# A change to a kernel

A Trainium2 kernel in Tile. Each change is traced through the code before it is run; then its result is given, and at the end why.

## The inputs

From the reference program:

~~~python
D_MODEL = 2048
BATCH = 1
SEQ = 256
DEPTH = 2
PLE_DIM = 256
N_EVEN = (DEPTH + 1) // 2
N_ODD = DEPTH // 2
CHUNK = 64
CONV_W = 4
EPS = 1e-6
A_DK = 128
A_WIDTH = D_MODEL // 2
A_HEADS = A_WIDTH // A_DK
A_DV = A_WIDTH // A_HEADS
A_QK = A_HEADS * A_DK
B_WIDTH = D_MODEL // 2
B_BLOCK = 128
B_BLOCKS = B_WIDTH // B_BLOCK
LRU_C = 8.0
C_DK = 128
C_DV = 256
C_WIDTH = D_MODEL
C_HEADS = C_WIDTH // C_DV
C_QK = C_HEADS * C_DK
EVEN_IN = 2 * A_QK + 2 * A_WIDTH + 2 * B_WIDTH
EVEN_MIX = A_WIDTH + B_WIDTH
ODD_IN = 2 * C_QK + 3 * C_WIDTH + 2 * C_HEADS
ODD_MIX = C_WIDTH
D_MIX = D_MODEL
SSD_INNER = D_MIX // 2
SSD_HEAD_DIM = 64
SSD_HEADS = SSD_INNER // SSD_HEAD_DIM
SSD_GROUPS = 2
SSD_HEADS_PER_GROUP = SSD_HEADS // SSD_GROUPS
SSD_STATE = 128
SSD_CONV = 4
SSD_CHUNK = 128
SSD_CONV_DIM = SSD_INNER + 2 * SSD_GROUPS * SSD_STATE
DT_MIN = 0.001
DT_MAX = 0.1
MLA_V_HEAD = 128
MLA_HEADS = (D_MIX - SSD_INNER) // MLA_V_HEAD
MLA_NOPE = 128
MLA_ROPE = 64
Q_BLOCK = 128
def setup_inputs(seed=0):
    out = dict(first_inputs(seed))
    for name, value in second_inputs(seed + 1).items():
        if name != "x":
            out[name + "_2"] = value
    return out
def setup_inputs(seed=0):
    import zlib
    import numpy as np
    out = dict(_drawn_inputs(seed))
    spreads = {}
    factors = {'e_norm': 3.027,
     'a_lb_logits': 7.955,
     'a_norm': 4.825,
     'b_b_r': 8.0,
     'b_b_i': 5.205,
     'o_norm': 3.657,
     'c_conv_b': 8.0,
     'c_b_i': 26.386,
     'c_norm': 7.61,
     'ple_norm': 2.953,
     'conv_b_2': 4.54,
     'd_skip_2': 4.789,
     'ssd_norm_g_2': 3.086,
     'q_a_norm_g_2': 8.0,
     'kv_a_norm_g_2': 8.0,
     'mla_q_norm_g_2': 8.0,
     'mla_k_norm_g_2': 8.0,
     'xattn_norm_g_2': 8.0,
     'mem_norm_g_2': 8.0,
     'xq_norm_g_2': 8.0,
     'xk_norm_g_2': 8.0,
     'ffn_norm_g_2': 3.09}
    for name, (base, spread) in spreads.items():
        noise = np.random.default_rng([zlib.crc32(name.encode()), seed]).standard_normal(out[name].shape)
        drawn = base * np.exp(spread * noise) if base else spread * noise
        out[name] = __import__('jax').numpy.asarray(drawn.astype(out[name].dtype))
    for name, factor in factors.items():
        out[name] = (out[name] * factor).astype(out[name].dtype)
    return out
~~~

## The kernel

This version passes the check below. Parts that the changes do not touch are left out, as marked.

~~~python
import heapq
from collections import deque
from contextlib import ExitStack
import numpy as np
import concourse.bass as bass
from concourse import mybir
F32 = mybir.dt.float32
F32R = mybir.dt.float32r
I32 = mybir.dt.int32
U8 = mybir.dt.uint8
AF = mybir.ActivationFunctionType
ALU = mybir.AluOpType
AX = mybir.AxisListType
PSUM = bass.MemoryType.PSUM
T = 256
# ... lines 16 to 48 left out
class Flow:
    def __init__(self):
        self.now, self.n, self.side, self.dense = 0.0, 0, [], deque()
    def spawn(self, gen, delay=0.0):
        heapq.heappush(self.side, (self.now + delay, self.n, gen))
        self.n += 1
# ... lines 55 to 62 left out
    def run(self):
        idle = 0
        while self.side or self.dense:
# ... lines 66 to 70 left out
            else:
                idle += 1
                assert self.side and idle < 1000, "nothing can go on"
                self._side()
def _body(tc, a, cst, msk, out):
    nc = tc.nc
    V, S, G, PE = nc.vector, nc.scalar, nc.gpsimd, nc.tensor
    with ExitStack() as ctx:
        def pool(name, bufs, **kw):
            return ctx.enter_context(tc.tile_pool(name=name, bufs=bufs, **kw))
# ... lines 81 to 85 left out
        u_p = pool("u", 7)
        w_p = pool("w", 6)
# ... lines 88 to 96 stand in the diff
            return u_p.tile(shape, dt, tag="u", name=name)
        def dunit(shape, name="d"):
            return d_p.tile(shape, F32, tag="d", name=name)
        def wtile(shape, name="w"):
            return w_p.tile(shape, F32, tag="w", name=name)
        def small(shape, name):
# ... lines 103 to 111 stand in the diff
            for d in rhs.shape[1:]:
                n *= d
            flow.spent(n / 2400 + 0.0135 if rhs.dtype == F32R else 2 * max(n / 1200 + 0.002, 0.109))
            PE.matmul(o, lhsT, rhs, start=start, stop=stop)
        def transpose(o, x, eye):
            flow.spent(0.218)
            PE.transpose(o, x, eye)
        def load(dst, src):
            tc.keep_in_program_order(nc.sync.dma_start(dst, src))
# ... lines 121 to 128 left out
        def first_loads(c):
            nc.sync.dma_start(
                h[:, :, c * 512:(c + 1) * 512],
                a["x"][0, :, c * 512:(c + 1) * 512].rearrange("(m p) n -> p m n", p=128),
            )
# ... lines 134 to 154 left out
        def vc(key, i=0):
            j = col[key] + i
            return vcols[:, j:j + 1]
        with tc.high_priority(offset=1000000):
            first_loads(0)
# ... lines 160 to 167 stand in the diff
                nn = sum(n for _, n in segs)
                raw = raw_p.tile([128, 2, 512], F32, tag="raw", name="raw")[:, :nk, :nn]
                at = 0
                for n0, n in segs:
                    nc.sync.dma_start(
                        raw[:, :, at:at + n],
                        w[k0 * 128:(k0 + nk) * 128, n0:n0 + n].rearrange("(k p) n -> p k n", p=128),
                    )
                    at += n
                hi = hl_p.tile([128, 2, 512], F32R, tag="hi", name="whi")[:, :nk, :nn]
                lo = hl_p.tile([128, 2, 512], F32R, tag="lo", name="wlo")[:, :nk, :nn]
                S.activation(hi, raw, AF.Copy)
# ... lines 180 to 183 left out
        def chunks(xt, ks, make, emit, done):
            held = []
            def chunk(i, k0, nk):
                def go():
                    if not held:
                        held.extend(make())
                    emit(held, i, k0, nk)
                    if k0 + nk - 1 == ks[-1]:
                        done(held)
                return (lambda: all(xt(k0 + j) is not None for j in range(nk)), go)
            return [chunk(i, k0, nk) for i, (k0, nk) in enumerate(groups(ks))]
        def tokens_chunks(done, xt, ks, w, n0, nn, *more):
            segs = ((n0, nn),) + more
            nn = sum(n for _, n in segs)
            def make():
                return [acc_p.tile([128, 512], F32, tag="acc", name="acc")[:, :nn] for _ in range(2)]
            def emit(ps, i, k0, nk):
                for k, hi, lo in wload(w, k0, nk, *segs):
                    xh, xl = xt(k)[:2]
                    for m in range(2):
                        s = slice(m * 128, m * 128 + 128)
                        mm(ps[m], xh[:, s], hi, start=k == ks[0], stop=False)
                        mm(ps[m], xh[:, s], lo, start=False, stop=False)
                        mm(ps[m], xl[:, s], hi, start=False, stop=k == ks[-1])
            return chunks(xt, ks, make, emit, done)
        def cols_chunks(done, xt, ks, w, n0):
            def make():
                return [acc_p.tile([128, 2, T], F32, tag="acc", name="acc") for _ in range(4)]
# ... lines 212 to 219 left out
            return chunks(xt, ks, make, emit, done)
        def tokens_by_cols(*args):
# ... lines 222 to 227 stand in the diff
            return pair[:, 0], pair[:, 1], pair
        def reader(pairs):
            def get(k):
                p = pairs[k // 4] if k // 4 < len(pairs) else None
                return None if p is None else (p[0][:, k % 4, :], p[1][:, k % 4, :], p[2][:, :, k % 4, :])
            return get
        def split(hi, lo, src, gain=None):
            if gain is None:
                S.activation(hi, src, AF.Copy)
                V.tensor_tensor(lo, src, hi.bitcast(F32), ALU.subtract)
            else:
                S.activation(hi, src, AF.Copy, scale=gain)
                V.scalar_tensor_tensor(lo, src, gain, hi.bitcast(F32), ALU.mult, ALU.subtract)
# ... lines 241 to 283 left out
        def res_add(ps, c):
            with hp():
                for m in range(2):
                    hs = h[:, m, c * 512:(c + 1) * 512]
# ... lines 288 to 299 left out
        def log1p(dst, z, shape):
            s = small(shape, "lg_s")
            s2 = small(shape, "lg_s2")
# ... lines 303 to 306 left out
            V.tensor_tensor(s2, s, s, ALU.mult)
            V.tensor_scalar(p, s2, 1.0 / 19, 1.0 / 17, ALU.mult, ALU.add)
            for n in (15, 13, 11, 9, 7, 5, 3):
                V.tensor_tensor(p, p, s2, ALU.mult)
                V.tensor_scalar(p, p, 1.0 / n, None, ALU.add)
            V.tensor_tensor(p, p, s2, ALU.mult)
            V.tensor_scalar(p, p, 1.0, 2.0, ALU.add, ALU.mult)
            V.tensor_tensor(dst, p, s, ALU.mult)
        def exp_neg_abs(dst, y, shape):
            ab = small(shape, "sp_a")
            V.scalar_tensor_tensor(ab, y, -1.0, y, ALU.mult, ALU.max)
            S.activation(dst, ab, AF.Exp, scale=-1.0)
        def softplus(dst, y, shape):
            z = small(shape, "sp_z")
            exp_neg_abs(z, y, shape)
            lg = small(shape, "sp_l")
            log1p(lg, z, shape)
# ... lines 324 to 334 stand in the diff
        def ple(i, pl):
            gb, parts, hl = [], [], []
            def prepare():
                pt = wtile([128, 2, T], "pt")
                load(pt, a["p"][i, 0].rearrange("(m p) n -> p m n", p=128))
# ... lines 340 to 346 stand in the diff
                    for m in range(2):
                        transpose(ps[:, j, m * 128:(m + 1) * 128], pt[:, m, j * 128:(j + 1) * 128], ident)
                split(pair[:, 0], pair[:, 1], ps)
                yield 2.0
                hl.append((pair[:, 0], pair[:, 1], pair))
            ss = small([128, 2, 4], "pss")
            def done(c):
                def go(pp):
                    u = unit([128, 2, 512], "pl")
                    for m in range(2):
                        with hp():
                            V.tensor_copy(u[:, m, :], pp[m])
                        sumsq(ss[:, m, c:c + 1], u[:, m, :])
                    parts.append(u)
                    if c == 3:
                        r = row_scale(ss, D)
                        for n in range(4):
                            for m in range(2):
                                V.scalar_tensor_tensor(
                                    parts[n][:, m, :], parts[n][:, m, :], r[:, m:m + 1],
                                    gb[n // 2][:, (n % 2) * 512:(n % 2 + 1) * 512], ALU.mult, ALU.mult,
                                )
                        pl.extend(parts)
# ... lines 370 to 373 left out
        def ple_gate(i, pairs, pl, after):
            def done(c):
                def go(ps):
                    with hp():
                        for m in range(2):
                            sg = wtile([128, 512], "sg")
                            S.activation(sg, ps[m], AF.Sigmoid)
                            V.tensor_tensor(sg, sg, pl[c][:, m, :], ALU.mult)
                            hs = h[:, m, c * 512:(c + 1) * 512]
                            V.tensor_tensor(hs, sg, hs, ALU.add)
                    flow.spawn(after(c), 3.0)
# ... lines 385 to 414 left out
        def spread(st):
            st["rbc"] = broadcast_rows(st["r"])
            return
            yield
        def normed(st, pairs, ss, gain, c):
            pairs.append(to_features(h_tile(c), None if gain is None else (lambda j: gain(c * 4 + j))))
            if ss is not None:
                res_sumsq(ss, c)
                if c == 3:
                    st["r"] = row_scale(ss, D)
                    flow.spawn(spread(st), 3.5)
            return
            yield
        x0, s0 = [], {}
        ss0 = small([128, 2, 4], "ss")
        w_in = a["e_w_in"][0]
        lb = one.tile([128, 8], F32, name="lb")
        oml = one.tile([128, 8], F32, name="oml")
# ... lines 433 to 440 stand in the diff
            yield from load_cols(16, [
# ... lines 442 to 462 left out
            yield 20.0
# ... lines 464 to 469 stand in the diff
                q = st["q"] = evac_rbc(ps, s0["rbc"], "q")
                sg = st["pf"] = unit([128, 4, T], "sg")
                S.activation(sg, q, AF.Sigmoid)
                V.tensor_tensor(q, q, sg, ALU.mult)
            def got_k(ps):
                k = st["k"] = evac_rbc(ps, s0["rbc"], "k")
                pf = st["pf"]
                S.activation(pf, k, AF.Sigmoid)
                S.activation(k, k, AF.Sigmoid, scale=-1.0)
                for j in range(4):
# ... lines 480 to 495 stand in the diff
            pb = wtile([128, 4, 128], "pb")
            G.memset(sf, 1.0)
            G.memset(pa, 0.0)
            G.memset(pb, 0.0)
            for n, m in enumerate(HGRN_LEVELS + (128,)):
                def halves(u):
                    return flat(u).rearrange("p (b two m) -> p b two m", two=2, m=m)
                qd = wtile([128, 512], "qd")
                V.tensor_tensor(
                    qd.rearrange("p (b m) -> p b m", m=m), halves(q)[:, :, 1, :], halves(pf)[:, :, 1, :], ALU.mult
# ... lines 506 to 508 left out
                elif m < 128:
                    kd = kds[n % 2]
                    G.tensor_tensor(kd, k, sf, ALU.mult)
# ... lines 512 to 514 left out
                if m < 128:
                    V.tensor_tensor(
# ... lines 517 to 527 stand in the diff
                            for st in range(2):
                                mm(
                                    sc[:, j, st, :], kd[:, j, st * 128:(st + 1) * 128],
                                    qd[:, j * 128 + st * 64:j * 128 + (st + 1) * 64], start=True, stop=True,
                                )
# ... lines 533 to 546 stand in the diff
                            mm(sc[:, j, :], kd[:, j, 0:128], qd[:, j * 128:(j + 1) * 128], start=True, stop=True)
                    S.copy(pa[:, :, 128:256], sc)
            eye = mk[:, len(HGRN_LEVELS) * 64:].unsqueeze(1).to_broadcast([128, 4, 128])
            for st in range(2):
                sc = mx_tile([128, 4, 128])
                with hp():
                    for j in range(4):
# ... lines 554 to 560 stand in the diff
                o = mx_tile([128, 4, 128])
                with hp():
# ... lines 563 to 569 left out
                S.copy(y[:, m, :], flat(o))
# ... lines 571 to 574 left out
            st_["y"], st_["rs"] = y, rs
        def hgrn_out(hf):
            def got(ps):
                g = dunit([128, 2, 512], "g")
                r = s0["r"]
                with hp():
                    for m in range(2):
                        S.activation(g[:, m, :], ps[m], AF.Sigmoid, scale=r[:, m:m + 1])
                        V.scalar_tensor_tensor(g[:, m, :], ps[m], r[:, m:m + 1], g[:, m, :], ALU.mult, ALU.mult)
                flow.spawn(finish(g), 2.0)
# ... lines 585 to 599 left out
        def lru_in(hf):
            def got(ps):
                flow.spawn(lru_mix(hf, evac_rbc(ps, s0["rbc"], "xb")))
            cols_by_tokens(got, reader(x0), K16, w_in, 4096 + hf * 512)
        def lru_mix(hf, xb):
# ... lines 605 to 623 left out
            for q in range(4):
                S.activation(th[:, q, :], th[:, q, :], AF.Tanh, scale=sp4[:, hf * 4 + q:hf * 4 + q + 1])
            G.tensor_tensor(gi, gi, xc, ALU.mult)
# ... lines 627 to 636 left out
            hs = rec
            for q in range(4):
                V.tensor_tensor_scan(hs[:, q, :], aa[:, q, :], th[:, q, :], 0.0, ALU.mult, ALU.add)
            hs_[hf]["hs"] = hs
        def lru_out(hf):
            def got(ps):
# ... lines 643 to 653 stand in the diff
                yp0[2 + hf] = hi, lo, pair
            cols_by_tokens(got, reader(x0), K16, w_in, 5120 + hf * 512)
        gbias = one.tile([128, 2, 8], F32, name="gbias")
        pos_i = one.tile([128, 2], I32, name="pos_i")
        def load_rest():
            yield from load_cols(120, [
# ... lines 660 to 662 left out
            load(gbias[:, 0, :], a["c_b_i"][0].partition_broadcast(128))
            load(gbias[:, 1, :], a["c_b_f"][0].partition_broadcast(128))
# ... lines 665 to 672 stand in the diff
            return st[key]
        def mix_out(yp, ks, w, gain, pairs, st=None, between=None, halves=False):
            def done(c):
                def go(ps):
                    res_add(ps, c)
                    flow.spawn(normed(st, pairs, None if st is None else stat(st), gain, c), 2.0)
                return go
            for c in range(4):
                if c == 2 and between is not None:
                    between()
                if halves and c == 0:
                    two = [tokens_chunks(done(n), reader(yp), ks, w, n * 512, 512) for n in range(2)]
                    half = len(two[0]) // 2
# ... lines 686 to 691 stand in the diff
        for hf in range(2):
            hgrn_out(hf)
            lru_out(hf)
        def out_and_ple(i, yp, ks, w, after, hook=None):
            pairs, pl, made = [], [], []
            at(lambda: flow.spawn(made[0], 1.0))
            mix_out(yp, ks, w, None, pairs, between=lambda: made.append(ple(i, pl)))
            if hook is not None:
                at(hook)
            ple_gate(i, pairs, pl, after)
        x1, s1 = [], {}
        out_and_ple(
            0, yp0, [0, 1, 2, 3, 8, 9, 10, 11, 4, 5, 6, 7, 12, 13, 14, 15], a["e_w_out"][0],
            lambda c: normed(s1, x1, stat(s1), lambda i: vc("o_norm", i), c),
        )
        w_in1 = a["o_w_in"][0]
# ... lines 708 to 734 left out
        def got_gates(gps):
            fb = small([128, 2, 8], "fb")
            v0 = vs1[0] = dunit([128, 2, 2, 256], "v")
            r = s1["r"]
            with hp():
                for m in range(2):
                    for dst, g in ((li, 0), (fb, 1)):
                        V.scalar_tensor_tensor(
                            dst[:, m, :], gps[m][:, g * 8:(g + 1) * 8], r[:, m:m + 1], gbias[:, g, :],
                            ALU.mult, ALU.add,
                        )
                    S.activation(v0[:, m, 0, :], gps[m][:, 16:272], AF.Copy, scale=r[:, m:m + 1])
            flow.spawn(gate_lanes(fb), 1.0)
        def gate_lanes(fb):
            nf = small([128, 2, 8], "nf")
            lf = small([128, 2, 8], "lf")
# ... lines 751 to 757 stand in the diff
            yield 2.0
            gl = rows_to_lanes(gt, 8)
# ... lines 760 to 770 left out
            S.activation(em, em, AF.Exp, scale=-1.0)
# ... lines 772 to 788 left out
        def qk_part(c):
            def got(ps):
                x = evac_rbc(ps, s1["rbc"], "qk")
                y = qk1[c] = unit([128, 4, T], "qkc")
                conv_taps(x, "ccb", "ccw", 4, 16, c * 4, y)
                S.activation(x, y, AF.Sigmoid)
                V.tensor_tensor(y, y, x, ALU.mult)
            cols_by_tokens(got, reader(x1), K16, w_in1, c * 512)
        def v_part(c, then=None):
            def got(ps):
                r = s1["r"]
                if c > 0:
                    vs1[c] = dunit([128, 2, 2, 256], "v")
                with hp():
                    for m in range(2):
                        dst = vs1[c][:, m].rearrange("p a b -> p (a b)") if c > 0 else vs1[0][:, m, 1, :]
                        S.activation(dst, ps[m], AF.Copy, scale=r[:, m:m + 1])
                if then is not None:
                    flow.spawn(then, 0.5)
# ... lines 808 to 811 left out
        def mlstm_mix(hf):
# ... lines 813 to 815 left out
            for c in range(2):
# ... lines 817 to 830 left out
                for j in range(2):
                    sc = mx_tile([128, 384])
# ... lines 833 to 868 left out
        def mlstm_out(c):
            held = {}
            def got(n):
                def go(ps):
# ... lines 873 to 886 left out
                    if n == 1:
                        flow.spawn(finish(g), 1.0)
                return go
            def finish(g):
                while c // 2 not in s8s:
# ... lines 892 to 900 left out
                yp1[c] = to_features(
                    lambda m, j: y[:, m, j // 2, (j % 2) * 128:(j % 2 + 1) * 128], lambda j: vc("c_norm", c * 4 + j)
# ... lines 903 to 911 stand in the diff
        for c in range(4):
            mlstm_out(c)
        x2, s2, gfb = [], {}, []
        def load_final():
            for j in range(2):
                gfb.append(unit([128, 1024], "gfb"))
                load(gfb[j], a["final_norm"][j * 1024:(j + 1) * 1024].partition_broadcast(128))
        def after1(c):
            res_sumsq(stat(s2), c)
            with hp():
                for m in range(2):
                    hs = h[:, m, c * 512:(c + 1) * 512]
                    V.tensor_tensor(hs, hs, gfb[c // 2][:, (c % 2) * 512:(c % 2 + 1) * 512], ALU.mult)
            yield 2.0
            x2.append(to_features(h_tile(c), lambda j: vc("attn0", c * 4 + j)))
            res_sumsq(stat(s2, "ss2"), c)
            if c == 3:
                r1 = row_scale(s2["ss"], D)
                ms = small([128, 2], "ms")
                r2 = small([128, 2], "r2")
                V.tensor_reduce(ms, s2["ss2"], AX.X, ALU.add)
                V.tensor_tensor(ms, ms, r1, ALU.mult)
                V.tensor_tensor(ms, ms, r1, ALU.mult)
# ... lines 935 to 941 stand in the diff
        def chained(ss, n, width, base, name):
# ... lines 943 to 952 left out
        def softmax(parts, scale, nm):
# ... lines 954 to 957 left out
            for i, (_, sc) in enumerate(parts):
                V.tensor_reduce(mxr[:, i:i + 1], sc, AX.X, ALU.max)
# ... lines 960 to 967 left out
        def mixers(l, x, sx, yy):
# ... lines 969 to 972 left out
            def got_latent(c):
                lo_c, hi_c = c * 368, (c + 1) * 368
                def go(ps):
# ... lines 976 to 1017 left out
            def bc_scores(bc):
                yield 13.0
                cbm = b["cbm"] = unit([128, 2, 384], "cbm")
                for g in range(2):
                    sc = mx_tile([128, 384])
# ... lines 1023 to 1027 left out
            def decay():
# ... lines 1029 to 1044 left out
                b["arows"] = to_lanes(alane, 16)
            def got_q(c):
                def go(ps):
                    if c == 0:
                        b["qn"] = [dunit([128, 8, 128], "qn") for _ in range(2)]
                        b["qr"] = dunit([128, 2, 8, 64], "qr")
                        b["ssq"] = small([128, 2, 8], "ssq")
                    for m in range(2):
# ... lines 1053 to 1059 stand in the diff
                    if c == 3:
                        flow.spawn(queries(), 1.0)
                tokens_by_cols(go, reader(qap), [0, 1, 2, 3], a["w_q_b_2"][l], c * 384, 384)
            def got_kv(c):
                def go(ps):
                    if c == 0:
                        b["kn"] = [dunit([128, 8, 128], "kn") for _ in range(2)]
                        b["vv"] = [dunit([128, 8, 128], "vv") for _ in range(2)]
                        b["ssk"] = small([128, 2, 8], "ssk")
                    for m in range(2):
                        pv = ps[m].rearrange("p (a b) -> p a b", a=2)
                        hs = slice(c * 2, c * 2 + 2)
                        with hp():
                            V.tensor_copy(b["kn"][m][:, hs, :], pv[:, :, 0:128])
                            S.activation(b["vv"][m][:, hs, :], pv[:, :, 128:256], AF.Copy, scale=b["cl"][:, m, 1:2])
                        for j in range(2):
                            sumsq(b["ssk"][:, m, c * 2 + j:c * 2 + j + 1], b["kn"][m][:, c * 2 + j, :])
                    if c == 3:
                        flow.spawn(keys(), 1.0)
                tokens_by_cols(go, reader(kvp), [0, 1, 2, 3], a["w_kv_b_2"][l], c * 512, 512)
            def rope(dst, src, n, heads):
                for m in range(2):
                    def tb(t):
                        return rtabs[l][:, n, m, t, :].unsqueeze(1).to_broadcast([128, heads, 32])
                    x1, x2 = src[:, m, :, 0:32], src[:, m, :, 32:64]
# ... lines 1085 to 1104 left out
            def rope_T(src, name):
                dst = unit([128, 4, T], name)
# ... lines 1107 to 1119 left out
            def queries():
                cq = b["cq"] = chained(b["ssq"], 8, 192, lambda m: b["cl"][:, m, 0:1].to_broadcast([128, 8]), "cq")
                V.tensor_scalar(cq, cq, 192.0 ** -0.5, None, ALU.mult)
                qrr = unit([128, 2, 8, 64], "qrr")
                rope(qrr, b["qr"], 0, 8)
                yield 1.0
                yield from nope_T(b["qn"], f"mq{l}", "qT")
                yield 8.0
                yield from rope_T(qrr, "qrT")
            def keys():
# ... lines 1130 to 1150 left out
                rope(kr1.unsqueeze(2), kr.unsqueeze(2), 1, 1)
                krr = unit([128, 2, 8, 64], "krr")
                for m in range(2):
                    V.tensor_tensor(
                        krr[:, m], kr1[:, m, :].unsqueeze(1).to_broadcast([128, 8, 64]),
                        ckr[:, m, :].unsqueeze(2).to_broadcast([128, 8, 64]), ALU.mult,
                    )
                while "qrT" not in b:
                    yield 1.0
                yield 9.0
# ... lines 1161 to 1169 stand in the diff
                sc = mx_tile([128, 384])
                parts = (sc[:, 0:128], sc[:, 128:384])
# ... lines 1172 to 1174 left out
                with hp():
                    for m in range(2):
# ... lines 1177 to 1179 left out
                        mm(parts[m], b["qrT"][rp, pr, ms_], b["krT"][rp, pr, 0:wd], start=False, stop=True)
# ... lines 1181 to 1206 left out
            def ssd_inputs(g):
# ... lines 1208 to 1216 left out
                for m in range(2):
                    def per_head(ap):
                        return ap.unsqueeze(2).to_broadcast([128, 8, 64])
                    gs = slice(g * 8, g * 8 + 8)
                    xv = xtm[:, m, :].rearrange("p (a b) -> p a b", a=8)
                    G.tensor_tensor(
                        xdt[:, m, :].rearrange("p (a b) -> p a b", a=8), xv, per_head(b["dt"][:, m, gs]), ALU.mult
                    )
                    G.tensor_tensor(xv, xv, per_head(mixcol[l][:, 2, gs]), ALU.mult)
                yssd[g], xdts[g] = xtm, xdt
            def ssd_decay(g, pr):
                if (g, pr) == (0, 0):
                    es["ab"] = [lanes(b["arows"], 0)]
                e = es[g, pr] = unit([128, 2, 384], "e")
                ab = es["ab"].pop(0)
                if g * 4 + pr + 1 < 8:
# ... lines 1233 to 1243 stand in the diff
                S.activation(e, e, AF.Exp, scale=-1.0)
                G.tensor_tensor(e, e, b["cbm"][:, g, :].unsqueeze(1).to_broadcast([128, 2, 384]), ALU.mult)
            def ssd_pair(g, pr):
# ... lines 1247 to 1254 left out
                        mm(o[:, 1, os_], e[:, j, 256:384], xdts[g][:, 1, fs], start=False, stop=True)
                ys = yssd[g][:, :, pr * 128:(pr + 1) * 128]
# ... lines 1257 to 1267 stand in the diff
                    args = [int(c) for c in step[1:]]
                    fn = {"A": mla_scores, "B": mla_values, "C": ssd_conv, "X": ssd_inputs, "E": ssd_decay,
                          "S": ssd_pair}[step[0]]
# ... lines 1271 to 1277 stand in the diff
                        b["ssy"] = small([128, 2, 2], "ssy")
                        b["rsy"] = small([128, 2, 2], "rsy")
                    zs = dunit([128, 2, 512], "zs")
                    with hp():
                        for m in range(2):
                            S.activation(zs[:, m, :], ps[m], AF.Silu, scale=sx["r"][:, m:m + 1])
                    flow.spawn(ssd_out(g, zs), 1.0)
                return go
            def ssd_out(g, zs):
                while f"ys{g}" not in b:
# ... lines 1288 to 1290 left out
                    V.tensor_tensor(y[:, m, :], y[:, m, :], zs[:, m, :], ALU.mult)
                    sumsq(ssy[:, m, g:g + 1], y[:, m, :])
# ... lines 1293 to 1305 stand in the diff
            cols_by_tokens(got_bc, reader(x), K16, w_in2, 2048)
# ... lines 1307 to 1310 left out
            for g in range(2):
                cols_by_tokens(got_xs(g), reader(x), K16, w_in2, 1024 + g * 512)
            two = [tokens_chunks(got_z(g), reader(x), K16, w_in2, g * 512, 512) for g in range(2)]
            for p in range(0, 8, 2):
                flow.dense.extend(two[0][p:p + 2] + two[1][p:p + 2])
                if p == 0:
                    at(lambda: b.update(z=True))
        def cross(l, x, sx, oo):
            b, mp = {}, [None] * 4
            def mem_features():
                b["ssm"] = small([128, 2, 4], "ssm")
                while len(x) < 4:
                    yield 1.0
                for c in range(4):
                    mu = unit([128, 2, 512], "mem")
# ... lines 1326 to 1333 stand in the diff
                    for m in range(2):
# ... lines 1335 to 1337 left out
                V.tensor_reduce(ms, b["ssm"], AX.X, ALU.add)
                rsqrt(rm, ms, 2, 1.0 / D)
            def heads_norm(ps, rr, nm):
                u = dunit([128, 2, 512], nm)
                s4 = small([128, 2, 4], nm + "s")
                with hp():
                    for m in range(2):
                        S.copy(u[:, m, :], ps[m])
# ... lines 1346 to 1348 left out
                c4 = chained(s4, 4, 128, lambda m: rr[:, m:m + 1].to_broadcast([128, 4]), nm + "c")
                return u, c4
            def heads_T(u, gain, nm):
                t = unit([128, 4, T], nm)
                for n in range(2):
# ... lines 1354 to 1359 left out
                    S.activation(t[:, n * 2:n * 2 + 2, :], ps, AF.Copy, scale=gain)
                b[nm] = t
            def got_q(ps):
# ... lines 1363 to 1369 stand in the diff
                yield
            def got_k(ps):
                xk, ckx = heads_norm(ps, b["rm"], "xk")
                for m in range(2):
# ... lines 1374 to 1380 stand in the diff
                xqT, xkT, pu, pts = b["xqT"], b["xkT"], [], []
                for m in range(2):
                    p = unit([128, 4, T], "xp")
                    for n in range(2):
                        ps = mx_tile([128, 2, T])
                        with hp():
                            for j in range(2):
                                mm(ps[:, j, :], xqT[:, n * 2 + j, m * 128:(m + 1) * 128], xkT[:, n * 2 + j, :],
                                   start=True, stop=True)
                        softmax(
                            [(p[:, n * 2 + j, :], ps[:, j, :]) for j in range(2)], b["cqx"][:, m, n * 2:n * 2 + 2], "xa"
# ... lines 1392 to 1398 stand in the diff
                        for m in range(2):
# ... lines 1400 to 1402 left out
                                )
# ... lines 1404 to 1409 stand in the diff
                yield 1.0
                pair = new_pair()
                hi, lo, _ = pair
                for n in range(2):
# ... lines 1414 to 1420 left out
                    split(hi[:, n * 2:n * 2 + 2, :], lo[:, n * 2:n * 2 + 2, :], op)
                oo.append(pair)
            def got_v(ps):
                xv = b["xv"] = dunit([128, 2, 512], "xv")
                with hp():
                    for m in range(2):
                        S.activation(xv[:, m, :], ps[m], AF.Copy, scale=b["rm"][:, m:m + 1])
# ... lines 1428 to 1431 left out
        def swiglu(l, x, sx, x_next, s_next):
            for c0, c1 in ((0, 3), (3, 6), (6, 9), (9, 11)):
# ... lines 1434 to 1439 left out
                def got_up(c, held=held, acts=acts):
                    def go(ps):
                        uu = evac_rbc(ps, sx["rbc"], "uu")
                        hi, lo, pair = new_pair()
                        with hp():
                            V.tensor_tensor(uu, uu, held["gg"], ALU.mult)
                            split(hi, lo, uu)
                        acts[c] = (hi, lo, pair)
                    return go
                def got_down(c, c1=c1):
                    def go(ps):
                        res_add(ps, c)
                        if c1 == 11 and l == 0:
                            flow.spawn(normed(s_next, x_next, stat(s_next), lambda i: vc("attn1", i), c), 2.0)
                        if c1 == 11 and l == 1:
                            for m in range(2):
                                s = slice(c * 512, (c + 1) * 512)
                                nc.sync.dma_start(out[0, m * 128:(m + 1) * 128, s], h[:, m, s])
# ... lines 1458 to 1486 left out
        return nc.dram_tensor(name, arr.shape, mybir.dt.from_np(arr.dtype), kind="ExternalInput").ap()
# ... lines 1488 to 1497 left out
~~~

## The check

Each version is built for the chip and then run in the instruction-level simulator with its race detector on. The run must end, and the outputs must be finite and agree with the reference within bounds. A version can fail by a data race, a semaphore race, a deadlock, NaN or inf, wrong values, a read of memory that it has not written, or a refusal by the build. The simulator fills memory that was never written with NaN and refuses most reads of bytes that still belong to an earlier tile. Tile gives a tile its slot at its first write; tiles of one tag take their slots in the order in which the code first writes them, while other ready work may be reordered; a deadlock over slots is found when the kernel is built.

## Change 1, to the kernel above

~~~diff
--- before.py
+++ after.py
@@ -88,9 +88,8 @@
         lb_p = pool("lb", 2)
         sm = pool("sm", 2)
         dram = pool("lanes", 2, space=bass.MemoryType.DRAM)
-        acc_p = pool("acc", 4, space=PSUM)
-        tr_p = pool("tr", 2, space=PSUM)
-        mx_p = pool("mx", 2, space=PSUM)
+        acc_p = pool("acc", 5, space=PSUM)
+        aux_p = pool("aux", 3, space=PSUM)
         def hp():
             return tc.high_priority(offset=4000)
         def unit(shape, name="u", dt=F32):
@@ -103,9 +102,9 @@
             p = one if name in ONCE else sm
             return p.tile(shape, F32, tag=name, name=name)
         def tr_tile(shape):
-            return tr_p.tile(shape, F32, tag="tr", name="tr")
+            return aux_p.tile(shape, F32, tag="aux", name="tr")
         def mx_tile(shape):
-            return mx_p.tile(shape, F32, tag="mx", name="mx")
+            return aux_p.tile(shape, F32, tag="aux", name="mx")
         flow = Flow()
         def mm(o, lhsT, rhs, start, stop):
             n = 1
@@ -160,8 +159,6 @@
             nc.sync.dma_start(cc[:, 0:256], cst[:, 0:256])
             for _ in load_cols(0, [("e_norm", rows("e_norm"))]):
                 pass
-            for c in range(1, 4):
-                first_loads(c)
             V.memset(mh, -0.5)
         def wload(w, k0, nk, *segs):
             with hp():
@@ -222,6 +219,8 @@
             flow.dense.extend(tokens_chunks(*args))
         def cols_by_tokens(*args):
             flow.dense.extend(cols_chunks(*args))
+        def at(fn):
+            flow.dense.append((lambda: True, fn))
         K16 = list(range(KT))
         def new_pair():
             pair = t_p.tile([128, 2, 4, T], F32R, tag="t", name="thl")
@@ -324,11 +323,12 @@
             V.scalar_tensor_tensor(dst, y, 0.0, lg, ALU.max, ALU.add)
         def conv_taps(x, bias, tap, ntile, rows_per_tap, t0, dst):
             for q in range(ntile):
-                V.tensor_scalar(
+                E = V
+                E.tensor_scalar(
                     dst[:, q, :], x[:, q, :], vc(tap, 3 * rows_per_tap + t0 + q), vc(bias, t0 + q), ALU.mult, ALU.add
                 )
                 for d in (1, 2, 3):
-                    V.scalar_tensor_tensor(
+                    E.scalar_tensor_tensor(
                         dst[:, q, d:], x[:, q, :T - d], vc(tap, (3 - d) * rows_per_tap + t0 + q),
                         dst[:, q, d:], ALU.mult, ALU.add,
                     )
@@ -340,7 +340,7 @@
                 for j in range(2):
                     gb.append(unit([128, 1024], "pgain"))
                     load(gb[j], a["ple_norm"][i, j * 1024:(j + 1) * 1024].partition_broadcast(128))
-                yield 6.0
+                yield 25.0
                 pair = unit([128, 2, 2, T], "pT", F32R)
                 ps = tr_tile([128, 2, T])
                 for j in range(2):
@@ -433,8 +433,8 @@
         sp4 = one.tile([128, 8], F32, name="sp4")
         def begin():
             for c in range(4):
-                flow.spawn(normed(s0, x0, ss0, lambda i: vc("e_norm", i), c))
-                yield 3.0
+                flow.spawn(normed(s0, x0, ss0, lambda i: vc("e_norm", i), c), c * 9.0)
+            yield 30.0
             mkf = unit([128, len(HGRN_LEVELS) * 64 + 128], "mkf")
             load(mkf, msk)
             V.tensor_copy(mk, mkf)
@@ -464,6 +464,21 @@
             yield from load_rest()
         hs_ = [{} for _ in range(2)]
         yp0 = [None] * 4
+        def hgrn_values():
+            def got(hf):
+                def go(ps):
+                    v = hs_[hf]["v"] = dunit([128, 2, 512], "v")
+                    with hp():
+                        for m in range(2):
+                            S.activation(v[:, m, :], ps[m], AF.Copy, scale=s0["r"][:, m:m + 1])
+                return go
+            two = [tokens_chunks(got(hf), reader(x0), K16, w_in, 2048 + hf * 512, 512) for hf in range(2)]
+            for i in range(0, 8, 2):
+                for n in range(i, i + 2):
+                    for hf in range(2):
+                        flow.dense.append(two[hf][n])
+                        if hf == 0 and n == i and i < 6:
+                            at(lambda c=i // 2 + 1: first_loads(c))
         def hgrn_half(hf):
             st = hs_[hf]
             def got_q(ps):
@@ -480,16 +495,13 @@
                     i = hf * 4 + j
                     V.tensor_scalar(pf[:, j, :], pf[:, j, :], oml[:, i:i + 1], lb[:, i:i + 1], ALU.mult, ALU.add)
                     V.tensor_scalar(k[:, j, :], k[:, j, :], oml[:, i:i + 1], None, ALU.mult)
-            def got_v(ps):
-                v = dunit([128, 2, 512], "v")
-                with hp():
-                    for m in range(2):
-                        S.activation(v[:, m, :], ps[m], AF.Copy, scale=s0["r"][:, m:m + 1])
-                flow.spawn(hgrn_mix(hf, st, st["q"], st["k"], st["pf"], v), 1.0)
+                flow.spawn(hgrn_mix(hf, st), 1.0)
             cols_by_tokens(got_q, reader(x0), K16, w_in, hf * 512)
             cols_by_tokens(got_k, reader(x0), K16, w_in, 1024 + hf * 512)
-            tokens_by_cols(got_v, reader(x0), K16, w_in, 2048 + hf * 512, 512)
-        def hgrn_mix(hf, st_, q, k, pf, v):
+        def hgrn_mix(hf, st_):
+            while hf == 1 and "hs" not in hs_[0]:
+                yield 1.0
+            q, k, pf, v = (st_[n] for n in ("q", "k", "pf", "v"))
             sf = unit([128, 4, T], "sf")
             pa = unit([128, 4, T], "pa")
             kds = [unit([128, 4, T], "kd") for _ in range(2)]
@@ -517,11 +529,11 @@
                         halves(sf)[:, :, 0, :], halves(sf)[:, :, 0, :],
                         halves(pf)[:, :, 1, m - 1:m].to_broadcast([128, 512 // m, m]), ALU.mult,
                     )
-                    V.tensor_tensor(
+                    G.tensor_tensor(
                         halves(pf)[:, :, 1, :], halves(pf)[:, :, 1, :],
                         halves(pf)[:, :, 0, m - 1:m].to_broadcast([128, 512 // m, m]), ALU.mult,
                     )
-                    yield 6.0
+                    yield 6.5
                     sc = mx_tile([128, 4, 2, 64])
                     with hp():
                         for j in range(4):
@@ -533,14 +545,13 @@
                     mask = mk[:, n * 64:(n + 1) * 64].rearrange("p (b m) -> p b m", m=m)
                     for st in range(2):
                         dst = pa[:, :, 0:128] if st == 0 else pb
-                        for j in range(4):
-                            V.copy_predicated(
-                                dst[:, j, :].rearrange("p (b two m) -> p b two m", two=2, m=m)[:, :, 1, :],
-                                mask,
-                                sc[:, j, st, :].rearrange("p (b m) -> p b m", m=m),
-                            )
+                        V.copy_predicated(
+                            dst.rearrange("p j (b two m) -> p j b two m", two=2, m=m)[:, :, :, 1, :],
+                            mask.unsqueeze(1).to_broadcast([128, 4, 64 // m, m]),
+                            sc[:, :, st, :].rearrange("p j (b m) -> p j b m", m=m),
+                        )
                 else:
-                    yield 4.0
+                    yield 6.0
                     sc = mx_tile([128, 4, 128])
                     with hp():
                         for j in range(4):
@@ -554,7 +565,7 @@
                         s = slice(st * 128, (st + 1) * 128)
                         mm(sc[:, j, :], k[:, j, s], q[:, j, s], start=True, stop=True)
                 V.copy_predicated(pa[:, :, 0:128] if st == 0 else pb, eye, sc)
-            yield 6.0
+            yield 8.0
             y = flat(sf).rearrange("p (m n) -> p m n", m=2)
             ss = small([128, 2, 4], "hss")
             for m in range(2):
@@ -643,11 +654,12 @@
                 z = evac_rbc(ps, s0["rbc"], "z")
                 sg = unit([128, 4, T], "sg")
                 S.activation(sg, z, AF.Sigmoid)
-                hs = hs_[hf]["hs"]
-                V.tensor_tensor(z, z, hs, ALU.mult)
                 V.tensor_tensor(z, z, sg, ALU.mult)
                 flow.spawn(finish(z), 2.0)
             def finish(z):
+                while "hs" not in hs_[hf]:
+                    yield 1.0
+                V.tensor_tensor(z, z, hs_[hf]["hs"], ALU.mult)
                 hi, lo, pair = new_pair()
                 split(hi, lo, z)
                 yield 4.0
@@ -665,8 +677,6 @@
             for l in range(2):
                 yield from block2_cols(l)
             load(pos_i, a["positions_2"][0].rearrange("(m p) -> p m", p=128))
-        def at(fn):
-            flow.dense.append((lambda: True, fn))
         def stat(st, key="ss"):
             if key not in st:
                 st[key] = small([128, 2, 4], key)
@@ -686,6 +696,7 @@
                     flow.dense.extend(two[0][:half] + two[1][:half] + two[0][half:] + two[1][half:])
                 elif not halves or c > 1:
                     tokens_by_cols(done(c), reader(yp), ks, w, c * 512, 512)
+        hgrn_values()
         for hf in range(2):
             hgrn_half(hf)
             lru_in(hf)
@@ -751,7 +762,7 @@
             V.tensor_scalar(nf, fb, -1.0, None, ALU.mult)
             softplus(lf, nf, [128, 2, 8])
             V.tensor_scalar(lf, lf, -1.0, None, ALU.mult)
-            yield 10.0
+            yield 16.0
             bcum = small([128, 2, 8], "bcum")
             cumsum_rows(bcum, lf, 8)
             V.tensor_tensor(gt, li, bcum, ALU.subtract)
@@ -903,9 +914,10 @@
                 )
             for n, off in ((0, 4096), (1, 6144)):
                 tokens_by_cols(got(n), reader(x1), K16, w_in1, off + c * 512, 512)
-        tokens_by_cols(got_gates, reader(x1), K16, w_in1, 8192, 16, (2048, 256))
         for hf in range(2):
             qk_part(hf)
+            if hf == 0:
+                tokens_by_cols(got_gates, reader(x1), K16, w_in1, 8192, 16, (2048, 256))
             qk_part(2 + hf)
             v_part(2 * hf)
             v_part(2 * hf + 1, mlstm_mix(hf))
@@ -935,7 +947,7 @@
                 rsqrt(r2, ms, 2, 1.0 / D)
                 r = s2["r"] = small([128, 2], "r")
                 V.tensor_tensor(r, r1, r2, ALU.mult)
-                flow.spawn(spread(s2), 5.0)
+                flow.spawn(spread(s2), 10.0)
                 for m in range(2):
                     V.tensor_scalar(h[:, m, :], h[:, m, :], r1[:, m:m + 1], None, ALU.mult)
         out_and_ple(1, yp1, K16, a["o_w_out"][0], after1, load_final)
@@ -1053,7 +1065,7 @@
                         pv = ps[m].rearrange("p (a b) -> p a b", a=2)
                         hs = slice(c * 2, c * 2 + 2)
                         with hp():
-                            S.copy(b["qn"][m][:, hs, :], pv[:, :, 0:128])
+                            V.tensor_copy(b["qn"][m][:, hs, :], pv[:, :, 0:128])
                             V.tensor_copy(b["qr"][:, m, hs, :], pv[:, :, 128:192])
                             for j in range(2):
                                 sumsq(b["ssq"][:, m, c * 2 + j:c * 2 + j + 1], pv[:, j, :])
@@ -1161,9 +1173,7 @@
                 yield from nope_T(kn, f"mk{l}", "kT")
                 yield 3.0
                 yield from rope_T(krr, "krT")
-                while "xs1" not in b or "cbm" not in b or "arows" not in b:
-                    yield 1.0
-                yield from steps()
+                yield from steps("A0 A1 A2 B0 A3 B1 A4 B2 A5 B3 A6 B4 A7 B5 B6 B7")
             probs, yssd, xdts, es = {}, {}, {}, {}
             def mla_scores(hd):
                 pr, rp = hd // 2, slice(hd % 2 * 64, hd % 2 * 64 + 64)
@@ -1233,11 +1243,12 @@
                     es["ab"].append(lanes(b["arows"], (g * 4 + pr + 1) * 2))
                 for j in range(2):
                     hd = g * 8 + pr * 2 + j
-                    V.scalar_tensor_tensor(
+                    E = V
+                    E.scalar_tensor_tensor(
                         e[:, j, 0:256], ab[:, j, :], b["acum"][:, 0, hd:hd + 1], cc[:, C_PBIG:C_PBIG + 256],
                         ALU.subtract, ALU.max,
                     )
-                    V.scalar_tensor_tensor(
+                    E.scalar_tensor_tensor(
                         e[:, j, 256:384], ab[:, j, 128:256], b["acum"][:, 1, hd:hd + 1], cc[:, C_PBIG:C_PBIG + 128],
                         ALU.subtract, ALU.max,
                     )
@@ -1257,11 +1268,15 @@
                 V.tensor_tensor(ys, o, ys, ALU.add)
                 if pr == 3:
                     b[f"ys{g}"] = yssd[g]
-            def steps():
-                for step in (
-                    "C0 A0 A1 A2 B0 A3 X0 B1 E00 A4 B2 E01 S00 A5 B3 E02 S01 A6 B4 E03 S02 A7 B5 S03 C1 "
-                    "B6 B7 X1 E10 E11 S10 E12 S11 E13 S12 S13"
-                ).split():
+            def ssd_steps():
+                while "xs0" not in b or "cbm" not in b or "arows" not in b or "krT" not in b:
+                    yield 0.5
+                yield from steps("C0 X0 E00 E01 S00 E02 S01 E03 S02 S03")
+                while "xs1" not in b:
+                    yield 0.5
+                yield from steps("C1 X1 E10 E11 S10 E12 S11 E13 S12 S13")
+            def steps(names):
+                for step in names.split():
                     if step == "B4":
                         while "z" not in b:
                             yield 0.5
@@ -1271,7 +1286,7 @@
                     more = fn(*args)
                     if more is not None:
                         yield from more
-                    yield {"A": 2.2, "B": 1.0, "C": 3.0, "X": 1.5, "E": 1.5, "S": 1.5}[step[0]]
+                    yield {"A": 2.2, "B": 1.2, "C": 9.0, "X": 2.0, "E": 2.5, "S": 2.0}[step[0]]
             def got_z(g):
                 def go(ps):
                     if g == 0:
@@ -1293,13 +1308,15 @@
                 rsqrt(rsy[:, :, g], ssy[:, :, g], 2, 1.0 / 512)
                 for m in range(2):
                     V.tensor_scalar(y[:, m, :], y[:, m, :], rsy[:, m, g:g + 1], None, ALU.mult)
-                yield 6.0
+                yield 12.0
                 yy[g] = to_features(
                     lambda m, j: y[:, m, j * 128:(j + 1) * 128], lambda j: vc(f"ssd{l}", g * 4 + j)
                 )
             def got_xs(g):
                 def go(ps):
                     b[f"xs{g}"] = evac_rbc(ps, sx["rbc"], "xbc")
+                    if g == 0:
+                        flow.spawn(ssd_steps(), 1.0)
                 return go
             for c in range(3):
                 got_latent(c)
@@ -1326,8 +1343,9 @@
                     load(mu, a["mem_2"][0, :, c * 512:(c + 1) * 512].rearrange("(m p) n -> p m n", p=128))
                     yield 4.5
                     if c == 3:
-                        while "xq" not in b:
+                        while "xqT" not in b:
                             yield 0.5
+                        yield 2.0
                     mp[c] = to_features(
                         lambda m, j, mu=mu: mu[:, m, j * 128:(j + 1) * 128], lambda j, c=c: vc(f"mn{l}", c * 4 + j)
                     )
@@ -1363,7 +1381,7 @@
                 b["xq"], cqx = heads_norm(ps, sx["r"], "xq")
                 V.tensor_scalar(cqx, cqx, 128.0 ** -0.5, None, ALU.mult)
                 b["cqx"] = cqx
-                flow.spawn(queries(), 2.0)
+                flow.spawn(queries(), 2.5)
             def queries():
                 heads_T(b["xq"], vc(f"xq{l}"), "xqT")
                 return
@@ -1374,7 +1392,7 @@
                     for j in range(4):
                         s = slice(j * 128, (j + 1) * 128)
                         V.tensor_scalar(xk[:, m, s], xk[:, m, s], ckx[:, m, j:j + 1], None, ALU.mult)
-                flow.spawn(attend(xk), 8.0)
+                flow.spawn(attend(xk), 6.5)
             def attend(xk):
                 heads_T(xk, vc(f"xk{l}"), "xkT")
                 yield 1.5
@@ -1392,7 +1410,7 @@
                         )
                         yield 0.5
                     pu.append(p)
-                yield 3.0
+                yield 2.0
                 for hd in range(4):
                     ps = tr_tile([128, 2, T])
                     with hp():
@@ -1404,6 +1422,7 @@
                     pt = wtile([128, 2, T], "pt")
                     S.copy(pt, ps)
                     pts.append(pt)
+                    yield 0.3
                 while "xv" not in b:
                     yield 0.5
                 xv = b["xv"]
~~~

### Trace

1. Hunks in order.
- PSUM pools: `acc` 4→5 slots; `tr` (2) and `mx` (2) merge into tag `aux` with 3 slots.
- `first_loads(1..3)` leave the prologue and are issued through `at(...)` in `hgrn_values`.
- `at` moves up. `E = V` is an alias in `conv_taps` and `ssd_decay`.
- `ple.prepare`, `begin`, `gate_lanes`, `after1`, `ssd_out`, `cross`: delays change.
- New `hgrn_values`: two `tokens_chunks` interleaved, tag `acc`, tag `d` tiles `v`.
- `hgrn_mix` is spawned from `got_k` and waits on `"hs"`.
- The `pf` update moves from V to G; four `copy_predicated` become one with five-dim views.
- `lru_out`: the `hs` product moves into `finish`.
- `got_gates` moves after `qk_part(0)`.
- `got_q` (MLA): `S.copy` becomes `V.tensor_copy` from PSUM.
- `steps` splits into an MLA list and `ssd_steps`.
- `mem_features` waits on `"xqT"`; `attend` gains a `yield 0.3`.

2. PSUM space. Old: 4+2+2 = 8 banks. New: 5+3 = 8. An `acc` tile is [128,512] or [128,2,256] fp32, 2048 B. The printed `aux` tiles are [128,2,T], [128,4,128], [128,4,2,64] and [128,384], each at most 512 fp32. The total equals the 8 banks that the Trainium skill, "PSUM — Partial Sum Buffer", gives per partition.

3. `acc` slots in `hgrn_values`. `make()` takes 2 tiles per half, and both halves stay open over 8 chunks: 4 live of 5. The following `cols_chunks` needs 4: one is free at once, three come back after the `S.activation(v...)` reads, which need two `d` slots. The size of `d_p` is left out.

4. Who writes `h` before it is read? Tile derives dependencies from trace order, so `first_loads(c)` must be traced before `normed(..., c)` reads `h_tile(c)`. The dense list comes out as: two[0][0], at(load 1), two[1][0], two[0][1], two[1][1], two[0][2], at(load 2), two[1][2], two[0][3], two[1][3], two[0][4], at(load 3), and so on. With 8 chunks over 16 k-tiles nk = 2, so chunk n needs `x0[n//2]`.

5. Running the flow clock. `begin` spawns `normed` for c = 0..3 at delays 0, 9, 18, 27. A chunk costs 2 k × 2 m × 3 = 12 `mm`, each `512/2400 + 0.0135` = 0.227, so 2.72. `normed(0)` spends 8 transposes × 0.218 = 1.74 if `to_features` transposes 4 × 2 blocks.
- two[0][0] ends near 4.5; load 1 is traced there, before 9.
- Three more chunks end near 12.6; `normed(1)` falls due at 9 inside that stretch and adds 1.74, giving 14.4.
- two[0][2] ends near 17.1; load 2 follows directly as the next dense item, before 18.
- two[1][2] ends at 19.8, `normed(2)` 21.5, two[0][3] and two[1][3] 27.0.

6. The last trip is tight. `normed(3)` is due at 27 and load 3 stands behind two[0][4], which by this count runs from about 27.0 to 29.7. Recount in hundredths: chunk = 12 × 0.2268 = 2.722; 8 chunks = 21.78; three `normed` = 5.23; sum 27.01 before two[0][4]. If the side task runs as soon as `now` ≥ 27, `normed(3)` reads `h[:, :, 1536:2048]` before `first_loads(3)` is traced, which is an unwritten read.

7. Does step 6 hold? It rests on three unprinted things: the count of transposes in `to_features`, the moment `begin` runs relative to `load_cols(0)`, and the rule in `Flow.run` and `spent`. Those lines (55–62, 66–70, 241–283) are left out. The clock offset matters: transposes in `load_cols(0, ...)` spent before `begin` shift the spawn times and chunks alike, leaving 27.01 against 27.0, a margin of 0.01. Any delay of `begin`'s clock origin or a smaller `normed` cost lets two[0][4] start first, and whether the side heap is then consulted before the zero-cost `at` item is also unprinted. If side tasks are polled after every dense item, `normed(3)` comes before load 3 in either case, since two[0][4] ends past 27; the same polling gives load 2 only 0.9 of margin. The printed lines neither establish nor exclude the fault.

8. The merged `copy_predicated`. Output view: [128, j=4, b, m] after indexing `two`, three free dims. For `pa[:, :, 0:128]` the steps are 256, 2m, 1; for `pb` 128, 2m, 1. The mask is `[128, 4, 64//m, m]` with step 0 on j; the source `sc[:, :, st, :]` is [128,4,b,m] with steps 128, m, 1. Shapes agree: b = 128/(2m) = 64/m. One PSUM input only. All operands start at partition 0. A broadcast mask of `mk` over j already appears as `eye`, with two free dims; here there are three. If the builder merges contiguous dims per operand (mask b,m → 64; `pb` j,b), element order and count, 256, still agree. Whether this opcode takes three free dims, the Trainium skill does not say.

9. `G.tensor_tensor` on `pf`: `pf` is a `u` unit in SBUF, so GpSimd may touch it. It writes half 1 and reads column m−1 of half 0, disjoint bytes. Its neighbours are `G.tensor_tensor(kd, k, sf)` and the V read of `halves(pf)[:, :, 1, m-1:m]` traced just before; that write-after-read now crosses engines and Tile tracks it on the tile.

10. Names. `st["v"]` is set by `hgrn_values`, whose chunks all precede `got_k`. `hgrn_mix(1)` waits for `hs_[0]["hs"]`, set by `lru_mix(0)`, spawned earlier. `finish` waits on `"hs"` before reading it. `got_gates` sets `vs1[0]` before `v_part(0)` writes `vs1[0][:, m, 1, :]`, since it stands ahead of `qk_part(2)`. `ssd_steps` keeps the three removed waits (`xs`, `cbm`, `arows`) and adds `krT`; the A and B steps read `qT`, `kT`, `krT`, `vv`, all made before `steps` starts, and B4 keeps its `"z"` wait. `"xqT"` is set in `heads_T` from `queries`, which does not depend on `mp[3]`.

11. Slots of `u` (7). At `hgrn_mix(0)`: pf, sf, pa and two `kd` make 5, with q, k and the `xb` of `lru_in(0)` on top if `evac_rbc` uses `u`; that line is left out. The mix releases its tiles, apart from `sf`, which lives on as `y`, without needing a later `u` tile, though in-order engine queues could close a cycle. `aux` users each write, get read and release in a short run; a fourth waits on the reader of one of the three before it, traced earlier. No cycle can be formed from printed lines.

12. MLA `V.tensor_copy` reads `pv` in PSUM into an fp32 SBUF tile; legal for VectorE, and same-bank use with `sumsq` is serialized by Tile.

13. Weighing. No fault is certain from the printed lines. Ranked by order met: a build refusal of the three-dim `copy_predicated`, a slot deadlock on `u`, `d` or `aux`, then the read of `h[:, :, 1536:2048]` in `normed(3)`. That read is the riskiest new access; it is closed by `at(lambda c=i // 2 + 1: first_loads(c))` only if the flow reaches it before the task delayed by `c * 9.0`, which depends on unprinted lines. The forecast is a pass, held with low confidence.

Verdict before the run: it passes the check (chance of passing: 52 in 100).

### Result

The version read memory that it had not written, or went out of bounds.

~~~text
RuntimeError: Attempt to read data for sbuf tensor h_93 (id: 9) accessed memory that's uninitialized
~~~

## Trying a fix

Step 6 holds the fault: `h_93` is the tile `h`, and the message names no columns. `normed(3)` at 27 likely overtakes `first_loads(3)` behind 27.01 of work. The repair tried here is to tie every first `normed(c)` to its load instead of to the clock alone.

~~~diff
--- before.py
+++ after.py
@@ -126,5 +126,7 @@
         h = one.tile([128, 2, D], F32, name="h")
         vcols = one.tile([128, 120 + 128 * 3], F32, name="vcols")
+        h_in = set()
         def first_loads(c):
+            h_in.add(c)
             nc.sync.dma_start(
                 h[:, :, c * 512:(c + 1) * 512],
@@ -432,7 +434,11 @@
         oml = one.tile([128, 8], F32, name="oml")
         sp4 = one.tile([128, 8], F32, name="sp4")
+        def first_normed(c):
+            while c not in h_in:
+                yield 0.5
+            yield from normed(s0, x0, ss0, lambda i: vc("e_norm", i), c)
         def begin():
             for c in range(4):
-                flow.spawn(normed(s0, x0, ss0, lambda i: vc("e_norm", i), c), c * 9.0)
+                flow.spawn(first_normed(c), c * 9.0)
             yield 30.0
             mkf = unit([128, len(HGRN_LEVELS) * 64 + 128], "mkf")
~~~

No `normed(c)` of the first block can now be traced before the load of its columns. The wait closes no circle: loads 1, 2 and 3 follow `two[0][0]`, `two[0][2]` and `two[0][4]`, which need only `x0[0]`, `x0[1]` and `x0[2]`. No tile is added. The remaining risk is a second fault hidden so far: the five-dim `copy_predicated` views, or a delay elsewhere. Chance of passing: 70 in 100.

The patched version passed the check.

The run confirms that tying each first `normed(c)` to its load removes the unwritten read; it does not show which of the three came first, and the patched version was not run on a chip. The patch cures the fault: the queued loads stay, and a first `normed(c)` may be traced later than `c * 9.0`. "behind 27.01 of work" is short: 27.01 is the count before `two[0][4]`, and load 3 follows that chunk, near 29.7. Both counts rest on left-out lines: the number of transposes in `to_features` and the rules in `Flow.run` and `spent`.

## Why change 1 failed

Tile draws dependencies from trace order (a rule of the builder, consistent with the message), so a read of `h` traced before its load gets no wait. Before the change, the prologue's `for c in range(1, 4)` traced all the loads ahead of these reads. The timer `c * 9.0` is tied to no load.

A chip would be harmed too (not run): the Trainium skill, "Trainium Architecture — The Big Picture", says engines synchronize only through semaphores, so this read could take stale SBUF bytes.

The trace in hindsight. Steps 5 and 6 reached the fault. Step 7 went wrong. It called the gap "a margin of 0.01", but that figure is the start of two[0][4]; load 3 comes at its end, about 2.7 past 27. The step also named "Any delay of `begin`'s clock origin" as a way out, although by its own words such an offset shifts spawn times and chunks alike and so leaves the gap as it is. The step said itself that, with polling after every dense item, "`normed(3)` comes before load 3 in either case", then closed with "neither establish nor exclude". The escape required either side-task time below 2.5, against the trace's own count of 5.23, or a scheduler that lets a due side task wait behind a further dense item, which no printed line shows.

Step 13 called this read "the riskiest new access", yet forecast a pass, and listed a build refusal and a slot deadlock ahead of it by order met, although steps 8 and 11 had found no printed support for either. The patched version keeps the merged `copy_predicated` and the `aux` pool, so neither was a fault.

To carry over. When a load moves from the prologue into a work queue while its reader is spawned on a fixed delay, compare the clock at the load's queue position, after the items ahead of it have finished, with the reader's due time for every trip. If the load comes later by that count and no flag gates the reader, forecast an unwritten read.
